# A change to a kernel

A Trainium2 kernel in Tile. Each change is traced through the code before it is run; then its result is given, and at the end why.

## The inputs

From the reference program:

~~~python
D_MODEL = 1024
BATCH = 1
SEQ = 256
DEPTH = 2
CTX_LEN = 256
GRID_W = 64
HEAD_DIM = 64
ATTN_WIDTH = D_MODEL // 2
N_HEADS = ATTN_WIDTH // HEAD_DIM
N_KV_HEADS = N_HEADS // 4
WINDOW = 128
ATTN_BLOCK = 128
ROPE_BASE = 10000.0
POOL_WINDOWS = (2, 4, 8, 16)
POOL_WIDTH = D_MODEL // 4
POOL_GROUP = POOL_WIDTH // 4
RET_HEADS = 4
RET_WIDTH = D_MODEL // 4
RET_DV = RET_WIDTH // RET_HEADS
RET_DK = RET_DV // 2
RET_CHUNK = 128
MIX_WIDTH = ATTN_WIDTH + POOL_WIDTH + RET_WIDTH
IN_SPLITS = (ATTN_WIDTH, N_KV_HEADS * HEAD_DIM, N_KV_HEADS * HEAD_DIM, POOL_WIDTH,
             RET_HEADS * RET_DK, RET_HEADS * RET_DK, RET_WIDTH, RET_WIDTH)
IN_WIDTH = ATTN_WIDTH + 2 * N_KV_HEADS * HEAD_DIM + POOL_WIDTH + 2 * RET_HEADS * RET_DK + 2 * RET_WIDTH
FFN_DIM = ((8 * D_MODEL // 3 + 127) // 128) * 128
N_EXPERTS = 8
TOP_K = 2
LN_EPS = 1e-5
NEG_INF = -1e30
kernel_name = "hybrid_flow_block"
_drawn_inputs = setup_inputs
def setup_inputs(seed: int = 0) -> dict:
    key = jax.random.key(seed)
    ks = jax.random.split(key, 32)
    f32 = jnp.float32
    def nrm(k, shape, s):
        return jax.random.normal(k, shape, f32) * s
    beta = (8.0 * DEPTH) ** -0.25
    nd, nm = (DEPTH + 1) // 2, DEPTH // 2
    base_decay = jnp.log(1.0 - 2.0 ** (-5.0 - jnp.arange(RET_HEADS, dtype=f32)))
    D = D_MODEL
    return {
        "x": nrm(ks[0], (BATCH, SEQ, D), 1.0),
        "c": nrm(ks[1], (BATCH, D), 1.0),
        "ctx": nrm(ks[2], (BATCH, CTX_LEN, D), 1.0),
        "c_ctx": nrm(ks[3], (D,), 1.0),
        "w_mod": nrm(ks[4], (DEPTH, D, 6 * D), D ** -0.5),
        "b_mod": nrm(ks[5], (DEPTH, 6 * D), 0.02),
        "w_in": nrm(ks[6], (DEPTH, D, IN_WIDTH), D ** -0.5),
        "attn_sink": nrm(ks[7], (DEPTH, N_HEADS), 0.5),
        "pool_w": nrm(ks[8], (DEPTH, len(POOL_WINDOWS), POOL_GROUP, POOL_GROUP), POOL_GROUP ** -0.5),
        "pool_scale": 1.0 + nrm(ks[9], (DEPTH, POOL_WIDTH), 0.1),
        "ret_log_decay_fwd": base_decay[None, :] * jnp.exp(nrm(ks[10], (DEPTH, RET_HEADS), 0.1)),
        "ret_log_decay_bwd": base_decay[None, :] * jnp.exp(nrm(ks[11], (DEPTH, RET_HEADS), 0.1)),
        "w_out": nrm(ks[12], (DEPTH, MIX_WIDTH, D), beta * MIX_WIDTH ** -0.5),
        "ln1_g": 1.0 + nrm(ks[13], (DEPTH, D), 0.02),
        "ln1_b": nrm(ks[14], (DEPTH, D), 0.02),
        "ln2_g": 1.0 + nrm(ks[15], (DEPTH, D), 0.02),
        "ln2_b": nrm(ks[16], (DEPTH, D), 0.02),
        "ffn_w_gate": nrm(ks[17], (nd, D, FFN_DIM), D ** -0.5),
        "ffn_w_up": nrm(ks[18], (nd, D, FFN_DIM), D ** -0.5),
        "ffn_w_down": nrm(ks[19], (nd, FFN_DIM, D), beta * FFN_DIM ** -0.5),
        "moe_router": nrm(ks[20], (nm, D, N_EXPERTS), D ** -0.5),
        "moe_w_gate": nrm(ks[21], (nm, N_EXPERTS, D, FFN_DIM), D ** -0.5),
        "moe_w_up": nrm(ks[22], (nm, N_EXPERTS, D, FFN_DIM), D ** -0.5),
        "moe_w_down": nrm(ks[23], (nm, N_EXPERTS, FFN_DIM, D), beta * FFN_DIM ** -0.5),
    }
def setup_inputs(seed=0):
    import zlib
    import numpy as np
    out = dict(_drawn_inputs(seed))
    spreads = {}
    factors = {'attn_sink': 64.0, 'pool_scale': 3.067, 'ret_log_decay_bwd': 2.844}
    for name, (base, spread) in spreads.items():
        noise = np.random.default_rng([zlib.crc32(name.encode()), seed]).standard_normal(out[name].shape)
        drawn = base * np.exp(spread * noise) if base else spread * noise
        out[name] = __import__('jax').numpy.asarray(drawn.astype(out[name].dtype))
    for name, factor in factors.items():
        out[name] = (out[name] * factor).astype(out[name].dtype)
    return out
~~~

## The kernel

This version passes the check below. Parts that the changes do not touch are left out, as marked.

~~~python
import math
from contextlib import ExitStack
from itertools import chain
import numpy as np
import concourse.bass as bass
import concourse.tile as tile
from concourse import mybir
from concourse.bass import ds
import concourse._compat as _compat
def _warn_once_fixed(msg, *args, **kwargs):
    pass
_compat.warn_once_per_call_stack = _warn_once_fixed
# ... lines 13 to 17 left out
OP = mybir.AluOpType
AX = mybir.AxisListType
ET = mybir.EngineType
PSUM = bass.MemoryType.PSUM
D = 1024
T = 256
NT = 512
L = 2
KT = 8
FT = 22
E = 8
HD = 64
# ... lines 30 to 43 left out
def _constants():
# ... lines 45 to 65 left out
    for m in range(128):
        d = m % HD
        pos = (t // 64 if d < HD // 2 else t % 64).astype(np.float32)
# ... lines 69 to 78 left out
    put("before", np.where(p[:, None] < p[None, :], 1.0, 0.0))
    put("ones", 1.0)
    put("slots", np.arange(128)[None, :])
# ... lines 82 to 88 stand in the diff
def _band():
    a = np.zeros((T, 4, T), np.float32)
    for g, w in enumerate(WINDOWS):
# ... lines 92 to 99 left out
def prep(x, c, ctx, c_ctx, w_mod, b_mod, w_in, attn_sink, pool_w, pool_scale, ret_log_decay_fwd,
# ... lines 101 to 122 left out
    rows = np.concatenate([np.concatenate(q), a(512, 1024)])
# ... lines 124 to 127 left out
    vec = []
# ... lines 129 to 160 left out
        self.on = True
# ... lines 162 to 167 left out
    def after(self, ap, write, eng=None):
        lo, hi, p = self.span(ap)
        t = 0.0
        for l, h, q, w, e, end in self.seen.get(ap.name, ()):
# ... lines 172 to 227 left out
        self.eng, self.name, self.pace = eng, name, pace
# ... lines 229 to 237 left out
    live = [[g, ()] for g in streams]
# ... lines 239 to 273 left out
def run(gen):
    for _ in gen:
        pass
def build(tc, a, dbg=None):
    nc = tc.nc
    pace = Pace()
    V, S, G, P, Y = (Engine(e, n, pace) for e, n in
                     ((nc.vector, "V"), (nc.scalar, "S"), (nc.gpsimd, "G"), (nc.tensor, "P"), (nc.sync, "D")))
    es = ExitStack()
    con = es.enter_context(tc.tile_pool(name="con", bufs=1))
    banks = ExitStack()
    scope = {"ps": banks.enter_context(tc.tile_pool(name="ps", bufs=8, space=PSUM))}
    es.enter_context(tc.manual_schedule())
    def bank(name="b"):
# ... lines 288 to 296 left out
    XT = con.tile([128, KT, NT], F32, name="XT")
# ... lines 298 to 304 left out
    MOD = [con.tile([128, 48, 2], F32, name=f"MOD{l}") for l in range(L)]
    NSINK = con.tile([128, L, 8], F32, name="NSINK")
    CNTI = con.tile([128, 4, E], I32, name="CNTI")
    RAW = [con.tile([128, 2048], F32, name=f"raw{i}") for i in range(2)]
# ... lines 309 to 313 left out
    def vec(l, off, n):
        return VEC[:, l * _VL + off:l * _VL + off + n]
# ... lines 316 to 322 left out
        P.matmul(out, lhsT=sh, rhs=mh, start=start, stop=False)
        P.matmul(out, lhsT=sh, rhs=ml, start=False, stop=False)
        P.matmul(out, lhsT=sl, rhs=mh, start=False, stop=stop)
# ... lines 326 to 336 left out
    order = weave([a["wib"][0, i] for i in range(4)], mods(0, 1) + mods(0, 2), WEAVE0)
# ... lines 338 to 343 left out
    pos = {"load": 0, "split": 0, "use": 0, "w": 0, "piece": 0, "held": False}
    slots = {}
# ... lines 346 to 372 left out
    def pump(ahead=1):
# ... lines 374 to 391 left out
    def turn(kind):
        i = pos["use"]
        return i < len(order) and order[i][0] == kind
# ... lines 395 to 410 left out
    def gemv(l, p, late=None):
# ... lines 412 to 429 left out
        V.tensor_tensor(MOD[l][:, 16 * p:16 * p + 16].rearrange("p (j t) i -> p j t i", j=4),
                        tv[:, :, :, 0:2],
                        vec(l, 16 * p, 16).rearrange("p (j t) -> p j t", j=4)[:, :, :, None].to_broadcast([128, 4, 4, 2]),
                        OP.add)
        yield ()
    def gemvs(l, *ps_, late=None):
        for p in ps_:
            yield from gemv(l, p, late if p == ps_[-1] else None)
    def half(name):
        return con.tile([128, T], F32, name=name, tag="half", bufs=2)
    def tmp(name):
        return scope["tmp"].tile([128, NT], F32, name=name, tag="w")
    def scales(l, which, g=None, b=None):
        sh, sc = (MOD[l][:, 8 * c:8 * c + 8] for c in ((0, 1) if which == 1 else (3, 4)))
        g2 = con.tile([128, KT, 2], F32, name=f"G{l}{which}")
        b2 = con.tile([128, KT, 2], F32, name=f"B{l}{which}")
        V.tensor_scalar(g2, sc, 1.0, None, op0=OP.add)
        V.tensor_tensor(b2, g2, b[:, :, None].to_broadcast([128, KT, 2]), OP.mult)
# ... lines 448 to 454 left out
        V.tensor_scalar(ag, vec(l, o, 8), ALPHA, None, op0=OP.mult)
        V.tensor_scalar(ab, vec(l, o + 8, 8), ALPHA, None, op0=OP.mult)
        return ag, ab
    def residual(l, chunk, f, b, h):
        s = tokens(h)
        V.scalar_tensor_tensor(XT[:, f, s], b, MOD[l][:, 8 * chunk + f, h:h + 1], XT[:, f, s], op0=OP.mult, op1=OP.add)
    def stats(k, h, st):
# ... lines 462 to 465 left out
        else:
            G.tensor_tensor(sq, XT[:, k, s], XT[:, k, s], OP.mult)
        yield (sq,)
        j = k % 2
        P.matmul(st[32 * j:32 * j + 32, :T], lhsT=ones32, rhs=XT[:, k, s], start=k < 2, stop=k >= KT - 2)
        P.matmul(st[64 + 32 * j:96 + 32 * j, :T], lhsT=ones32, rhs=sq, start=k < 2, stop=k >= KT - 2)
    def spread(red, n, outs):
        h = n // 2
        nt = red.shape[1]
        w = con.tile([128, nt, n], F32, name="w", tag=f"sp{n}", bufs=2)
        m_, q_ = red[:, :, :h], red[:, :, h:]
        V.tensor_tensor(w[:, :, :h], m_, m_, OP.mult)
        V.tensor_tensor(w[:, :, h:], q_, w[:, :, :h], OP.subtract)
        V.tensor_scalar(w[:, :, h:], w[:, :, h:], 0.0, None, op0=OP.max)
        S.activation(w[:, :, h:], w[:, :, h:], AF.Sqrt, bias=eps)
        V.reciprocal(w[:, :, h:], w[:, :, h:])
        V.tensor_tensor(w[:, :, :h], m_, w[:, :, h:], OP.mult)
# ... lines 483 to 498 left out
    def warm(func):
        S.activation(dummy, eps, func)
    def norm(st, out):
        s = half("ssb")
        S.activation(s, st[:, :T], AF.Copy)
        yield (s,)
        b = bank()
        for j in range(2):
            P.transpose(b[:, 128 * j:128 * j + 128], s[:, 128 * j:128 * j + 128], IDENT)
        red = con.tile([128, 2, 2], F32, name="red", tag="red", bufs=2)
        V.reduce_sum(red, b[:, :T].rearrange("p (j v h r) -> p j v h r", v=2, h=2, r=32)[:, :, :, :, 0], axis=AX.X)
        rm = bank()
        yield from spread(red, 2, [(rm[:, :T], rm[:, T:])])
        out.append((rm[:, :T], rm[:, T:]))
        yield ()
    def apply_norm(k, h, nm):
        xk = XT[:, k:k + 2, tokens(h)]
        rs, mr = (x[:, None, :].to_broadcast([128, 2, T]) for x in nm)
        V.tensor_tensor(xk, xk, rs, OP.mult)
        V.tensor_tensor(xk, xk, mr, OP.subtract)
    def keep(k, h, ag, ab):
        xk = XT[:, k, tokens(h)]
        S.activation(xk, xk, AF.Identity, bias=ab[:, k:k + 1], scale=ag[:, k:k + 1])
    def modulate(k, h, gb, slot=None):
        pair = con.tile([128, 2, T], F32, name="pair", tag=f"pair{h if slot is None else slot}", bufs=1)
        for i in range(2):
            S.activation(pair[:, i], XT[:, k + i, tokens(h)], AF.Identity, scale=gb[0][:, k + i, h:h + 1],
                         bias=gb[1][:, k + i, h:h + 1])
# ... lines 527 to 541 left out
    def open_mixer(l):
        M = ExitStack()
        at = M.enter_context(tc.tile_pool(name=f"at{l}", bufs=1))
        scope["tmp"] = M.enter_context(tc.tile_pool(name=f"tm{l}", bufs=8 - l))
# ... lines 546 to 552 left out
        l, at = t["l"], t["at"]
# ... lines 554 to 594 left out
        return all(x in t["have"] for x in n)
# ... lines 596 to 638 left out
        l, at = t["l"], t["at"]
# ... lines 640 to 643 left out
        sb, pe_, nms = {}, {}, {}
# ... lines 645 to 753 left out
        l, at = t["l"], t["at"]
# ... lines 755 to 758 left out
        red = at.tile([128, 8 - 4 * l, 4], F32, name="hred")
# ... lines 760 to 805 left out
        sp = spread(red, 4, outs)
# ... lines 807 to 824 left out
        parts = [(n, st) for st in range(2 - t["l"]) for n in "pra"]
# ... lines 826 to 878 left out
    at = t0["at"]
# ... lines 880 to 930 left out
    accs = [bank() for _ in range(6)]
# ... lines 932 to 1025 left out
    sts, done = [None, None], [0, 0]
# ... lines 1027 to 1031 left out
    scope["tmp"] = Fs.enter_context(tc.tile_pool(name="tmf", bufs=4))
    def norm_and_feed(h, sts, gb):
        nms = []
# ... lines 1035 to 1046 left out
    def gate_up(w, bs, h, n):
        for i in range(2):
            for k in range(KT):
                c = slice(256 * k + 128 * i, 256 * k + 128 * i + 128)
                s = slice(T * h, T * h + n)
                if i == 0 and k % 2 == 0:
                    yield (HL[:, k:k + 2, s],)
                mm3(bs[i][:, s], w[0][:, c], w[1][:, c], HH[:, k, s], HL[:, k, s], k == 0, k == KT - 1)
            yield ()
    ws, bs = [], []
# ... lines 1057 to 1096 left out
    def down(out, m, f, w, s):
        c = slice(1024 * (f % 2) + 128 * m, 1024 * (f % 2) + 128 * m + 128)
        h1, h0 = hs[f]
        mm3(out, w[0][:, c], w[1][:, c], h1[:, s], h0[:, s], f in (0, FL), f in (FL - 1, FT - 1))
# ... lines 1101 to 1103 left out
        bs = [bank() for _ in range(KT)]
# ... lines 1105 to 1131 left out
    sts, done = [None, None], [0, 0]
    accs = []
# ... lines 1134 to 1144 left out
        accs.extend(bank() for _ in range(3))
# ... lines 1146 to 1160 left out
        nms = []
# ... lines 1162 to 1171 left out
    RGU = []
# ... lines 1173 to 1175 left out
        RGU.append(rg.enter_context(tc.tile_pool(name="rg", bufs=1)).tile([128, 4096], F32, name="rgu0"))
# ... lines 1177 to 1184 left out
    YT = XT[:, :, T:]
# ... lines 1186 to 1225 left out
    wr = Bx.enter_context(tc.tile_pool(name="wr", bufs=1))
    RGU.insert(0, wr.tile([128, 4096], F32, name="rgu1"))
    AHEAD = [[wr.tile([128, 2048], F32, name=f"p{u}{i}", tag=f"g{3 * u - 6 + i}") for i in range(3)] for u in (2, 3)]
    RD = RAW
    rt = Bx.enter_context(tc.tile_pool(name="rt", bufs=1))
    FC = FT // 2
    NU = E * FC
    eid = [None] * E
    stream = {}
# ... lines 1235 to 1243 left out
    def load_gu(u):
        if u < NU:
            for c in ((slice(0, 2048), slice(2048, 4096)) if u == NU - 1 else (slice(0, 4096),)):
                Y.dma_start(RGU[u % 2][:, c], src_of(u)[:, c])
    def load_d(u):
        if u < NU:
            Y.dma_start(RD[u % 2], src_of(u)[:, 4096:])
# ... lines 1251 to 1269 left out
    def split_g(u, i, parts=1):
        if u < NU:
            q = (2 * part.get(u, u) + i) % 3
            n = 2048 // parts
            for j in range(parts):
                c = slice(n * j, n * j + n)
                split(RGU[u % 2][:, 2048 * i:2048 * i + 2048][:, c], GHI[q][:, c], GLO[q][:, c])
                yield ("rest",)
            if i == 1 and not stream:
                load_gu(u + 2)
    def split_d(u, parts=1, eng=None):
        if u < NU:
            n = 2048 // parts
            for j in range(parts):
                c = slice(n * j, n * j + n)
                split(RD[u % 2][:, c], DHI[u % 2][:, c], DLO[u % 2][:, c], eng)
                yield ("rest",)
            load_d(u + 2)
    load_first(1, d=False)
    Dp.close()
    sp = Dp.enter_context(tc.tile_pool(name="sp", bufs=1, side="right"))
    SP = sp.tile([128, 3072], F32R, name="SP")
    BEFORE, ONES = SP[:, 0:128], SP[:, 128:256]
    V.tensor_copy(BEFORE, cst("before"))
# ... lines 1294 to 1297 left out
    sts, done = [None, None], [0, 0]
    nms = []
# ... lines 1300 to 1315 left out
    def normed():
        yield from sums(0, sts, done)
        yield from norm(sts[0], nms)
# ... lines 1319 to 1321 left out
    def by_token():
# ... lines 1323 to 1345 left out
        LG = rt.tile([128, 2, E], F32, name="LG")
# ... lines 1347 to 1350 left out
    def to_tokens():
        yield from normed()
        yield from by_token()
    merge(pace, pump, to_tokens(), last_out())
    AHEAD.append([con.tile([128, 2048], F32, name=f"p4{i}", tag=t) for i, t in enumerate(("wh0", "wl0", "wh1"))])
    load_first(4)
    LG = box["LG"]
    pace.on = False
# ... lines 1359 to 1361 left out
    def rank(dst, v, n, tmp):
        sh = [128, n, 8, 8]
        gt, eq = (x[:, :64 * n].rearrange("p (n e j) -> p n e j", e=8, j=8) for x in tmp)
        vj = v[:, :, None, :].to_broadcast(sh)
        ve = v[:, :, :, None].to_broadcast(sh)
        V.tensor_tensor(gt, vj, ve, OP.is_gt)
        V.tensor_tensor(eq, vj, ve, OP.is_equal)
        V.tensor_tensor(eq, eq, ex("eless")[:, None].to_broadcast(sh), OP.mult)
        V.tensor_tensor(gt, gt, eq, OP.add)
        V.reduce_sum(dst, gt, axis=AX.X)
    SEL = rt.tile([128, 2, E], F32, name="SEL")
    SELR = rt.tile([128, 2, E], F32R, name="SELR")
    NAT = rt.tile([128, 6, E], F32, name="NAT")
    C0 = con.tile([128, 1], I32, name="C0")
    rank(SEL, LG, 2, (half("gt"), half("eq")))
    V.tensor_scalar(SELR, SEL, 2.0, None, op0=OP.is_lt)
    SEL = SELR.bitcast(F32)
    box["lo"]()
    b = bank()
    P.matmul(b[:, :E], lhsT=BEFORE, rhs=SELR[:, 0], start=True, stop=True)
    P.matmul(b[:, E:3 * E], lhsT=ONES, rhs=SELR[:, 0:1].to_broadcast([128, 2, E]), start=True, stop=False)
    P.matmul(b[:, E:2 * E], lhsT=BEFORE, rhs=SELR[:, 1], start=False, stop=False)
    P.matmul(b[:, 2 * E:3 * E], lhsT=ONES, rhs=SELR[:, 1], start=False, stop=True)
# ... lines 1385 to 1388 left out
    OS = [sp.tile([128, T], F32R, name=f"os{i}") for i in range(3)]
# ... lines 1390 to 1392 left out
    HT = [SP[:, 2048 + 512 * i:2560 + 512 * i].rearrange("p (v n) -> p v n", v=2) for i in range(2)]
    OGS = sp.tile([128, 2, 2, 128], F32R, name="og")
    OG = [OGS[:, :, n] for n in range(2)]
    XE = [XE2[:, 0], XE2[:, 1], XE3]
    YE = XE3.rearrange("p k v q -> p (k v q)").rearrange("p (j v n) -> p j v n", j=2, v=2)
    banks.close()
    ps8 = Bx.enter_context(tc.tile_pool(name="ps8", bufs=1, space=PSUM))
    BK = [ps8.tile([128, 512], F32, name=f"bk{i}") for i in range(8)]
    count = {"ye": 0, "ht": 0}
    KEPT = [half("kept") for _ in range(2)]
    HX = [t[:, i] for t in (con.tile([128, 2, T], F32, name="hx", tag=f"pair{j}", bufs=1) for j in range(2)) for i in range(2)]
    def one_hot(n, pos, og=None):
        og = OG[n] if og is None else og
# ... lines 1406 to 1420 stand in the diff
                for v, src in ((0, TH), (1, TL)):
# ... lines 1422 to 1432 stand in the diff
            P.matmul(bb[0][:, 128 * i:128 * i + 128], lhsT=og[:, i], rhs=IDR, start=True, stop=True)
        V.tensor_copy(OS[x], bb[0])
        for i in range(2):
            P.matmul(bb[1][:, 0:2], lhsT=og[:, i], rhs=gates[:, i], start=i == 0, stop=i == 1)
        V.tensor_copy(GS[x][:, 0:2], bb[1][:, 0:2])
        V.tensor_tensor(GS[x][:, 2:3], GS[x][:, 0:1], GS[x][:, 1:2], OP.add)
        yield
    def halves(*bs):
        return lambda i: (bs[i % len(bs)][:, :T], bs[i % len(bs)][:, T:], bs[i % len(bs)])
    def gate_up(u, x, ks, b=None):
        if b is None:
            b = BK[4 + 2 * (u % 2)]
        for k in ks:
            q = (2 * part.get(u, u) + k // 4) % 3
            c = slice(512 * (k % 4), 512 * (k % 4) + 512)
            mm3(b, XE[x][:, k, 0], XE[x][:, k, 1], GHI[q][:, c], GLO[q][:, c], k == 0, k == KT - 1)
    def swi(u):
        b = BK[4 + 2 * (u % 2)]
        h = HX[2 * (u % 2)]
        S.activation(h, b[:, :256], AF.Silu)
        V.tensor_tensor(h, h, b[:, 256:], OP.mult)
    def flips(u):
        b = BK[4 + 2 * (u % 2)]
        h = HX[2 * (u % 2)]
        for i in range(2):
            P.transpose(b[:, 128 * i:128 * i + 128], h[:, 128 * i:128 * i + 128], IDENT)
        ht = HT[count["ht"] % 2]
        count["ht"] += 1
        split(b[:, :256], ht[:, 0], ht[:, 1])
        return ht
    def accs(s):
        return BK[2 * (s % 2):2 * (s % 2) + 2]
    def down_to(acc, w, ht, c):
        for kk in range(2):
            for hf in range(2):
                sl = slice(1024 * kk + 512 * hf, 1024 * kk + 512 * hf + 512)
                mm3(acc[hf], ht[:, 0, 128 * kk:128 * kk + 128], ht[:, 1, 128 * kk:128 * kk + 128],
                    DHI[w][:, sl], DLO[w][:, sl], c == 0 and kk == 0, c == FC - 1 and kk == 1)
    def down_e(u, ht):
        s, c = divmod(u, FC)
        down_to(accs(s), u % 2, ht, c)
    def weighted(acc, x, ye=None):
        if ye is None:
            ye = YE[:, count["ye"] % 2]
            count["ye"] += 1
# ... lines 1478 to 1483 stand in the diff
        for j, (b_, x, hf) in enumerate(todo):
            ye = yes[j]
            for k2 in range(2):
                b = bs[k2]
                for kk in range(2):
                    k = 2 * k2 + kk
# ... lines 1490 to 1571 stand in the diff
            self.parts = 128 // m
            self.nk = KT // self.parts
            self.h, self.ht = h[:, :T // self.parts], ht[:, :2 * m]
        def gate_up(self, gu, ks, b):
            m, n = self.m, self.parts
            b = b[:, :NT // n].rearrange("p (i n) -> p i n", i=2)
            for k in ks:
                w = gu[k // 4][:, 512 * (k % 4):512 * (k % 4) + 512].rearrange("p (i h n) -> p h i n", i=2, h=n)
                for j in range(n):
                    P.matmul(b[m * j:m * j + m], lhsT=self.xs(k)[:, :m], rhs=w[:, j], start=k == 0, stop=k == KT - 1)
        def swish(self, b):
            n = T // self.parts
            S.activation(self.h, b[:, :n], AF.Silu)
            V.tensor_tensor(self.h, self.h, b[:, n:2 * n], OP.mult)
        def turn(self, b):
# ... lines 1587 to 1597 left out
        def down(self, rows, c):
            m, n = self.m, self.parts
            w = min(D // n, 512)
            for kk in range(2):
                for o in range(0, D, w):
# ... lines 1603 to 1612 stand in the diff
        ye = XE2[:, 0].rearrange("p k v q -> p (k v q)")[:, 1024:].rearrange("p (v n) -> p v n", v=2)
        follow = REPEAT if again else FOLLOW
        def out(u):
            f.down(first_d(u), u)
# ... lines 1617 to 1655 left out
    def beside_first(m):
        area = halves(BK[0], BK[1])
# ... lines 1658 to 1660 left out
        og = SP[:, 2048:2688].rearrange("p (i q) -> p i q", i=2)
        for i in range(2):
            for j, (s, w) in enumerate(((1, 128), (1, 128), (2, 64))):
                V.tensor_scalar(og[:, i, 128 * j:128 * j + w], cst("slots")[:, :w], 128.0 * (j % 2) + 1.0, pos_of(s)[:, i],
                                op0=OP.add, op1=OP.is_equal)
        yield
        for k in range(KT):
            for v, src in ((0, TH), (1, TL)):
                for i in range(2):
                    P.matmul(BK[v][:, :320], lhsT=src[:, i, 128 * k:128 * k + 128], rhs=og[:, i], start=i == 0, stop=i == 1)
                for j, x in enumerate((XE[1][:, k, v], XE3[:, k, v], XS[:, k, v])):
# ... lines 1672 to 1674 left out
                    else:
                        S.activation(x, o, AF.Copy)
            yield
        for j in range(2):
            yield from gather_out(1 + j, og[:, :, 128 * j:128 * j + 128], gates_of(1), area(0))
# ... lines 1680 to 1689 stand in the diff
                            cst("slots")[:, None, :m].to_broadcast([128, 128 // m, m]), 1.0, pos[:, i], op0=OP.add,
                            op1=OP.is_equal)
    def gather_few(area, m):
        for k2 in range(KT // 2):
            b = area(k2)
            for kk in range(2):
                for v, src in ((0, TH), (1, TL)):
                    for i in range(2):
                        k = 2 * k2 + kk
                        P.matmul(b[:, 128 * kk + 64 * v:128 * kk + 64 * v + m], lhsT=src[:, i, 128 * k:128 * k + 128],
# ... lines 1700 to 1706 stand in the diff
        n = 1 + len(few)
        units = []
        for c in range(FC):
            units.append((0, c))
            units += [(1 + i // FC, i % FC) for i in range(len(few) * c, len(few) * c + len(few))]
        stream.update({u0 + i: (([s] + few)[j], c) for i, (j, c) in enumerate(units)})
        end = u0 + len(units)
        part.update({u0 + n * c: u0 + c for c in range(FC)})
        nxt = s + 1 + len(few)
        x = nxt % 2
        side = []
        def swish(b, h):
            w = h.shape[1]
            S.activation(h, b[:, :w], AF.Silu)
            V.tensor_tensor(h, h, b[:, w:2 * w], OP.mult)
# ... lines 1722 to 1731 left out
        def few_in(u, ks):
            f.gate_up((RGU[u % 2][:, :2048], RGU[u % 2][:, 2048:]), ks, BK[4])
            if ks[-1] == KT - 1:
                load_gu(u + 2)
                f.swish(BK[4])
# ... lines 1737 to 1743 stand in the diff
                yield
                for j in range(0, parts, 2):
# ... lines 1746 to 1769 stand in the diff
                    for i in range(2):
                        P.matmul(b[:, v], lhsT=src[:, i, 128 * k:128 * k + 128], rhs=OGS[:, i], start=i == 0, stop=i == 1)
                S.activation(XE3[:, k], b[:, :, 1], AF.Copy)
                xk = XL[k // 4][:, k % 4, :m]
                V.tensor_copy(xk, b[:, 0, 0, :m])
                V.tensor_tensor(xk, xk, b[:, 1, 0, :m], OP.add)
# ... lines 1776 to 1782 stand in the diff
            if side:
                try:
# ... lines 1785 to 1793 stand in the diff
            for xe, b, _ in here:
                gate_up(u, xe, range(0, 4), b)
            few_in(u + 1, range(0, KT))
            if len(few) == 2 and c == FC // 2:
                from_stash(m)
            for xe, b, _ in here:
                if xe == 2:
                    f.turn(BK[4][:, T:])
                gate_up(u, xe, range(4, 8), b)
                swish(b, HX[1 + xe])
# ... lines 1804 to 1818 stand in the diff
            down_to(HEAVY[0][2], u % 2, hts[0], c)
# ... lines 1820 to 1826 stand in the diff
                side.append(gather_few(lambda i: BK[6 + i % 2][:, :T], m))
            if c < FC - 1:
                run(split_g(u + n, 1, 2))
# ... lines 1830 to 1871 stand in the diff
    IDR = sp.tile([128, 128], F32R, name="IDR")
    def pos_of(s):
        return (POSN if s == 0 else POSM)[:, :, s:s + 1]
    def gates_of(s):
        return GH[:, :, s]
# ... lines 1877 to 1882 left out
    turn = rt.tile([128, E], F32, name="turn")
    BP = rt.tile([128, 6, E], F32, name="BP")
    many = rt.tile([128, E], F32, name="many")
    few = rt.tile([128, 1], F32, name="few")
# ... lines 1887 to 1892 left out
        V.tensor_tensor(CNT[:, 0], NAT[:, 4], cst("first"), OP.add)
# ... lines 1894 to 1937 left out
    def tokens_of(s):
        return nc.values_load(C0[0:1, 0:1] if s == 0 else CNTI[0:1, 0, s:s + 1], engines=mybir.ALL_ENGINES,
                              min_val=0, max_val=T)
    number = {0: tokens_of(0)}
# ... lines 1942 to 1956 left out
    for s in range(1, E):
        eid[s] = nc.values_load(CNTI[0:1, 1, s:s + 1], engines=[ET.SP], min_val=0, max_val=E - 1)
    for s in (1, 3, 5):
        for i in range(2):
            lookup[FC * s + 1 + i] = nc.values_load(CNTI[0:1, 2 + i, s:s + 1], engines=[ET.SP], min_val=0, max_val=NU - 1)
# ... lines 1962 to 2008 stand in the diff
def kernel(**inputs):
    import concourse.bacc as _bacc
    from concourse.bass_utils import run_bass_kernel_spmd as _run
# ... lines 2012 to 2023 left out
~~~

## The check

Each version is built for the chip and then run in the instruction-level simulator with its race detector on. The run must end, and the outputs must be finite and agree with the reference within bounds. A version can fail by a data race, a semaphore race, a deadlock, NaN or inf, wrong values, a read of memory that it has not written, or a refusal by the build. The simulator fills memory that was never written with NaN and refuses most reads of bytes that still belong to an earlier tile. Tile gives a tile its slot at its first write; tiles of one tag take their slots in the order in which the code first writes them, while other ready work may be reordered; a deadlock over slots is found when the kernel is built. The race detector takes semaphore waits and drains, with what follows from them, as order. Queue order serves between TensorE's matmuls and transposes, except in the row-tile case below; on another engine it does not order a compute instruction's write after an earlier compute instruction's read, whatever the distance. It also counts as data races, when nothing orders them, two engines on one PSUM bank and 32-partition quadrant, reads included; two matmuls from different row tiles of one tiling mode into one bank and quadrant; and two Pool instructions in which different Q7 cores both read or both write the same 16 partitions, the cores being counted from each operand's start partition. A wait on an engine's compute instruction covers its earlier compute instructions. Most reads of SBUF or PSUM bytes last written under another tensor's name are refused, padding included.

## Change 1, to the kernel above

~~~diff
--- before.py
+++ after.py
@@ -82,7 +82,7 @@
     e = np.arange(8)
     put("eless", (e[None, :] < e[:, None]).astype(np.float32).reshape(1, 64))
     put("eidx", e[None, :])
-    order = np.array([[0, 1, 2, 3, 4, 5, 6, 7], [0, 1, 7, 6, 2, 3, 4, 5], [0, 1, 7, 2, 6, 3, 4, 5], [0, 1, 7, 2, 6, 3, 5, 4]])
+    order = np.array([[0, 1, 2, 3, 4, 5, 6, 7], [0, 1, 7, 6, 4, 2, 3, 5], [0, 1, 7, 2, 6, 3, 4, 5], [0, 1, 7, 2, 6, 3, 5, 4]])
     put("order", np.diff(order, axis=0, prepend=0).reshape(1, 32))
     put("first", np.where(e == 0, 1024.0, 0.0)[None, :])
     return ca, cb, cc
@@ -1406,15 +1406,19 @@
         for i in range(2):
             V.tensor_scalar(og[:, i], cst("slots"), 128.0 * n + 1.0, pos[:, i], op0=OP.add, op1=OP.is_equal)
         return og
-    def gather(n, pos, gates, x, area):
-        if n == 0:
-            one_hot(n, pos)
-            yield
-        yield from gather_in(n, x, area)
-        yield from gather_out(x, OG[n], gates, area(KT // 2))
-    def gather_in(n, x, area, ks=range(KT // 2)):
-        og = OG[n]
-        for k2 in ks:
+    def gather(s, few, area):
+        one_hot_of(s, few)
+        yield
+        yield from gather_in(s % 2, area)
+        yield from gather_out(s % 2, OG[0], gates_of(s), area(KT // 2))
+    def one_hot_of(s, few):
+        if few:
+            one_hot_few(pos_of(s), 64)
+        else:
+            one_hot(0, pos_of(s))
+    def gather_in(x, area):
+        og = OG[0]
+        for k2 in range(KT // 2):
             bb = area(k2)
             for kk in range(2):
                 k = 2 * k2 + kk
@@ -1422,11 +1426,7 @@
                     for i in range(2):
                         P.matmul(bb[kk][:, 128 * v:128 * v + 128], lhsT=src[:, i, 128 * k:128 * k + 128],
                                  rhs=og[:, i], start=i == 0, stop=i == 1)
-            if len(bb) == 3:
-                S.activation(XE[x][:, 2 * k2:2 * k2 + 2], bb[2].rearrange("p (k v q) -> p k v q", k=2, v=2), AF.Copy)
-            else:
-                for kk in range(2):
-                    S.activation(XE[x][:, 2 * k2 + kk], bb[kk].rearrange("p (v q) -> p v q", v=2), AF.Copy)
+            S.activation(XE[x][:, 2 * k2:2 * k2 + 2], bb[2].rearrange("p (k v q) -> p k v q", k=2, v=2), AF.Copy)
             yield
     def gather_out(x, og, gates, bb):
         for i in range(2):
@@ -1478,6 +1478,13 @@
         S.activation(ye[:, 0], acc, AF.Copy, scale=GS[x][:, 2:3])
         V.scalar_tensor_tensor(ye[:, 1], acc, GS[x][:, 2:3], ye[:, 0].bitcast(F32), op0=OP.mult, op1=OP.subtract)
         return ye
+    def add_rows(k, b, last):
+        if last:
+            for kk in range(2):
+                residual(1, 5, k + kk, b[:, T * kk:T * kk + T], 0)
+            done[0] += 2
+        else:
+            V.tensor_tensor(YT[:, k:k + 2], YT[:, k:k + 2], b.rearrange("p (k t) -> p k t", k=2), OP.add)
     def scatter_of(todo, bs, last=False):
         yes = [weighted(b, x) for b, x, hf in todo[:2]]
         yield
@@ -1490,82 +1497,32 @@
                     for v in range(2):
                         P.matmul(b[:, T * kk:T * kk + T], lhsT=ye[:, v, 128 * k:128 * k + 128], rhs=OS[x],
                                  start=v == 0, stop=v == 1)
-                if last:
-                    for kk in range(2):
-                        residual(1, 5, 4 * hf + 2 * k2 + kk, b[:, T * kk:T * kk + T], 0)
-                    done[0] += 2
-                else:
-                    yv = YT[:, 4 * hf + 2 * k2:4 * hf + 2 * k2 + 2]
-                    V.tensor_tensor(yv, yv, b.rearrange("p (k t) -> p k t", k=2), OP.add)
+                add_rows(4 * hf + 2 * k2, b, last)
                 if k2 == 1 and j + 2 < len(todo):
                     yes.append(weighted(*todo[j + 2][:2]))
                 yield
-    def scatter(s):
-        return scatter_of([(b, s % 2, hf) for hf, b in enumerate(accs(s))], (BK[5], BK[7]), s + 1 == E)
-    def drain(s):
-        u = FC * s + FC - 1
-        x = (s + 1) % 2
-        run(split_g(u + 1, 0, 2))
-        swi(u)
-        gate_up(u + 1, x, range(0, 4))
-        run(split_g(u + 1, 1, 2))
-        ht = flips(u)
-        gate_up(u + 1, x, range(4, 6))
-        down_e(u, ht)
-        sc = scatter(s)
-        next(sc)
-        gate_up(u + 1, x, range(6, 8))
-        run(sc)
-        swi(u + 1)
-        run(split_g(u + 2, 0, 2))
-        run(split_d(u + 1))
-    def segment(places):
-        side = []
-        first, last = places[0], places[-1]
-        def aside(c):
-            if side:
-                try:
-                    next(side[0])
-                    if c >= 9:
-                        run(side[0])
-                except StopIteration:
-                    side.pop(0)
-        for s in places:
-            x = s % 2
-            for c in range(FC):
-                u = FC * s + c
-                if s == first and c == 0:
-                    if s == 1:
-                        run(split_g(u, 0, 2))
-                        gate_up(u, x, range(0, 4))
-                        run(split_g(u, 1, 2))
-                        gate_up(u, x, range(4, 8))
-                        run(split_d(u, 2))
-                    continue
-                if s > first or c > 1 or s == 1:
-                    run(split_g(u, 0, 2))
-                    swi(u - 1)
-                gate_up(u, x, range(0, 4))
-                run(split_g(u, 1, 2))
-                rows = split_d(u, 2)
-                next(rows)
-                ht = flips(u - 1)
-                aside(c)
-                gate_up(u, x, range(4, 8))
-                run(rows)
-                down_e(u - 1, ht)
-                if c == 0:
-                    side.append(scatter(s - 1))
-                if c == 2 and s + 1 < E:
-                    side.append(gather(0, pos_of(s + 1), gates_of(s + 1), (s + 1) % 2, halves(BK[5], BK[7])))
-                if c == 7 and s + 1 == E:
-                    for f in range(KT):
-                        G.tensor_scalar(YT[:, f], YT[:, f], MOD[1][:, 40 + f, 0:1], None, op0=OP.mult)
-                        G.tensor_tensor(XT[:, f, :T], XT[:, f, :T], YT[:, f], OP.add)
-        for g in side:
-            run(g)
-        if last + 1 < E:
-            drain(last)
+    def finish(act, turn, outer, scatter):
+        nms.clear()
+        sts[:], done[:] = [None, None], [0, 0]
+        spare = [BK[4], BK[6]]
+        scope["bank"] = lambda: spare[0] if spare.reverse() is None else None
+        def last_rows_out():
+            act()
+            turn()
+            warm(AF.Sqrt)
+            outer()
+            for _ in scatter():
+                yield ()
+        pace.on = True
+        merge(pace, pump, normed(), last_rows_out())
+        pace.on = False
+        del scope["bank"]
+        OUT = RGU[NU % 2][:, :KT * T].rearrange("p (k t) -> p k t", k=KT)
+        for k in range(0, KT, 2):
+            apply_norm(k, 0, nms[0])
+            for i in (k, k + 1):
+                S.activation(OUT[:, i], XT[:, i, :T], AF.Identity, bias=vec(1, 72 + i, 1), scale=vec(1, 64 + i, 1))
+            nc.sync.dma_start(a["out"][:, k:k + 2], OUT[:, k:k + 2])
     class Few:
         def __init__(self, m, xs, h, ht, outs):
             self.m, self.xs, self.outs = m, xs, outs
@@ -1603,10 +1560,20 @@
                     j = o * n // D
                     P.matmul(self.outs[o // w if n == 1 else 0][m * j:m * j + m, :w], lhsT=self.ht[:, m * kk:m * kk + m],
                              rhs=rows[:, D * kk + o:D * kk + o + w], start=c == 0 and kk == 0, stop=c == FC - 1 and kk == 1)
-        def to_tokens(self, ye, j, c, b):
+        def to_tokens(self, ye, j, c, b, x=0):
             p = slice(self.m * j, self.m * j + self.m)
             for v in range(2):
-                P.matmul(b, lhsT=ye[p, v, 128 * c:128 * c + 128], rhs=OS[0][p], start=v == 0, stop=v == 1)
+                P.matmul(b, lhsT=ye[p, v, 128 * c:128 * c + 128], rhs=OS[x][p], start=v == 0, stop=v == 1)
+        def scatter(self, acc, x, bs, last):
+            ye = weighted(acc[:, :D // self.parts], x)
+            yield
+            for k2 in range(KT // 2):
+                b = bs[k2 % 2]
+                for kk in range(2):
+                    j, c = divmod(2 * k2 + kk, self.nk)
+                    self.to_tokens(ye, j, c, b[:, T * kk:T * kk + T], x)
+                add_rows(2 * k2, b, last)
+                yield
     def first_place(m, again, side):
         f = Few(m, lambda k: HX[k // 2][:, 128 * (k % 2):128 * (k % 2) + 128], sil.rearrange("p k n -> p (k n)"), KEPT[0],
                 BK[2:4])
@@ -1680,10 +1647,83 @@
     XS = XE2[:, 0].rearrange("p k v q -> p (k v q)")[:, :1024].rearrange("p (k v q) -> p k v q", k=KT, v=2)
     XL = [HX[1].rearrange("p (k q) -> p k q", q=64), sil.rearrange("p k n -> p (k n)").rearrange("p (k q) -> p k q", q=64)]
     HEAVY = ((1, BK[6], BK[0:2]), (2, BK[7], BK[2:4]))
-    def from_stash(m):
+    def from_stash(m, xs=XS):
         for i in range(2):
             k4 = slice(4 * i, 4 * i + 4)
-            V.tensor_tensor(XL[i][..., :m], XS[:, k4, 0, :m].bitcast(F32), XS[:, k4, 1, :m].bitcast(F32), OP.add)
+            V.tensor_tensor(XL[i][..., :m], xs[:, k4, 0, :m].bitcast(F32), xs[:, k4, 1, :m].bitcast(F32), OP.add)
+    def places(todo, side):
+        kinds = dict(todo)
+        before = []
+        def few_of(u):
+            return Few(64, lambda k: XL[k // 4][:, k % 4], HX[2 * (u % 2)], HX[2 * (u % 2)][:, 128:], accs(u // FC)[:1])
+        def bank_of(u):
+            return BK[4 + 2 * (u % 2)]
+        def inner(u, ks):
+            if kinds[u // FC]:
+                few_of(u).gate_up((RGU[u % 2][:, :2048], RGU[u % 2][:, 2048:]), ks, bank_of(u))
+            else:
+                gate_up(u, (u // FC) % 2, ks)
+        def act(u):
+            if kinds[u // FC]:
+                few_of(u).swish(bank_of(u))
+            else:
+                swi(u)
+        def turn(u):
+            if kinds[u // FC]:
+                few_of(u).turn(bank_of(u)[:, T:])
+            else:
+                before.append(flips(u))
+        def outer(u):
+            s, c = divmod(u, FC)
+            if kinds[s]:
+                few_of(u).down(RD[u % 2], c)
+                load_d(u + 2)
+            else:
+                down_to(accs(s), u % 2, before.pop(), c)
+        def scatter(s):
+            last = s + 1 == E
+            if kinds[s]:
+                return few_of(FC * s).scatter(accs(s)[0], s % 2, (BK[5], BK[7]), last)
+            return scatter_of([(b, s % 2, hf) for hf, b in enumerate(accs(s))], (BK[5], BK[7]), last)
+        def aside(n):
+            for _ in range(n):
+                while side and next(side[0], side) is side:
+                    side.pop(0)
+        u0 = FC * todo[0][0]
+        for s, few in todo:
+            for c in range(FC):
+                u = FC * s + c
+                if few and c == 0:
+                    from_stash(64, XE[s % 2])
+                if not few:
+                    run(split_g(u, 0, 2))
+                if u > u0:
+                    act(u - 1)
+                inner(u, range(0, 4))
+                if not few:
+                    run(split_g(u, 1, 2))
+                    rows = split_d(u, 2)
+                    next(rows)
+                if u > u0:
+                    turn(u - 1)
+                aside(2 if c < 9 else 8)
+                inner(u, range(4, 8))
+                if not few:
+                    run(rows)
+                if u > u0:
+                    outer(u - 1)
+                if few:
+                    load_gu(u + 2)
+                if u > u0 and c == 0:
+                    side.append(scatter(s - 1))
+                if c == 1 and s + 1 < E:
+                    side.append(gather(s + 1, kinds[s + 1], halves(BK[5], BK[7])))
+                if c == 7 and s + 1 == E:
+                    for f in range(KT):
+                        G.tensor_scalar(YT[:, f], YT[:, f], MOD[1][:, 40 + f, 0:1], None, op0=OP.mult)
+                        G.tensor_tensor(XT[:, f, :T], XT[:, f, :T], YT[:, f], OP.add)
+        aside(100)
+        finish(lambda: act(NU - 1), lambda: turn(NU - 1), lambda: outer(NU - 1), lambda: scatter(E - 1))
     def one_hot_few(pos, m):
         for i in range(2):
             V.tensor_scalar(OG[0][:, i].rearrange("p (j q) -> p j q", q=m),
@@ -1700,7 +1740,7 @@
                                  rhs=OG[0][:, i, :m], start=i == 0, stop=i == 1)
             S.activation(XS[:, 2 * k2:2 * k2 + 2, :, :m], b.rearrange("p (k v q) -> p k v q", k=2, v=2)[..., :m], AF.Copy)
             yield
-    def group(s, few, m):
+    def group(s, few, m, then):
         u0 = FC * s
         f = Few(m, lambda k: XL[k // 4][:, k % 4], HX[0], HX[0][:, 128:], (BK[5],))
         parts, nk = f.parts, f.nk
@@ -1737,7 +1777,10 @@
         def few_out(u):
             f.down(RD[u % 2], units[u - u0][1])
             load_d(u + 2)
-        def first_few():
+        def keep_few():
+            for i in range(4 // parts):
+                S.activation(KEPT[i], BK[5][:, T * i:T * i + T], AF.Copy)
+        def kept_few(bs):
             ye = OG[1]
             for c in range(nk):
                 weighted(KEPT[c // 2][:, 128 * (c % 2):128 * (c % 2) + 128], 0, ye)
@@ -1746,24 +1789,26 @@
                     if j:
                         yield
                     for i in range(2):
-                        f.to_tokens(ye, j + i, 0, BK[6 + i][:, :T])
+                        f.to_tokens(ye, j + i, 0, bs[i][:, :T])
                     for i in range(2):
                         y = YT[:, nk * (j + i) + c]
-                        V.tensor_tensor(y, y, BK[6 + i][:, :T], OP.add)
+                        V.tensor_tensor(y, y, bs[i][:, :T], OP.add)
             yield
+        def hand_over():
+            yield from kept_few((BK[6], BK[7]))
             yield from gather_out(0, OG[0], gates_of(few[1]), (BK[6][:, :T], BK[7][:, :T]))
-            one_hot(0, pos_of(nxt))
+            one_hot_of(nxt, then)
+        run(split_g(u0, 0, 2))
         if s == 1:
-            run(split_g(u0, 0, 2))
             one_hot_few(pos_of(few[0]), m)
             from_stash(m)
-            gate_up(u0, 1, range(0, 4), BK[6])
-            run(split_g(u0, 1, 2))
-            load_gu(u0 + 2)
-            gate_up(u0, 1, range(4, 8), BK[6])
-            swish(BK[6], HX[2])
-            run(split_d(u0))
-        else:
+        gate_up(u0, 1, range(0, 4), BK[6])
+        run(split_g(u0, 1, 2))
+        load_gu(u0 + 2)
+        gate_up(u0, 1, range(4, 8), BK[6])
+        swish(BK[6], HX[2])
+        run(split_d(u0))
+        if s > 1:
             for k in range(KT):
                 b = BK[k % 6].rearrange("p (v n q) -> p v n q", v=2, n=2)
                 for v, src in ((0, TH), (1, TL)):
@@ -1776,7 +1821,7 @@
             run(gather_out(2, OG[1], gates_of(s), (BK[0][:, :T], BK[1][:, T:])))
         run(gather_out(0, OG[0], gates_of(few[0]), (BK[4][:, T:], BK[5][:, T:])))
         if len(few) == 1:
-            one_hot(0, pos_of(nxt))
+            one_hot_of(nxt, then)
         else:
             one_hot_few(pos_of(few[1]), m)
         def aside():
@@ -1785,9 +1830,6 @@
                     next(side[0])
                 except StopIteration:
                     side.pop(0)
-        sc = scatter_of([(b, xe, hf) for xe, _, bs in HEAVY for hf, b in enumerate(bs)],
-                        (BK[6], BK[7]) if len(few) == 2 else (BK[4], BK[7]))
-        gn = gather_in(0, x, halves(BK[0], BK[1]), range(2 * len(few) - 2, 4))
         for c in range(FC):
             u = u0 + c * n
             here = HEAVY if c else HEAVY[1:]
@@ -1804,15 +1846,14 @@
             few_out(u + 1)
             if len(few) == 2:
                 if c == FC // 2:
-                    for i in range(4 // parts):
-                        S.activation(KEPT[i], BK[5][:, T * i:T * i + T], AF.Copy)
+                    keep_few()
                 few_in(u + 2, range(0, 4))
                 hts = turned()
                 few_in(u + 2, range(4, 8))
                 if c == FC - 3:
-                    side.append(gather_in(0, x, halves(BK[6], BK[7]), range(0, 2)))
+                    side.append(gather_in(x, halves(BK[6], BK[7])))
                 if c == FC // 2:
-                    side.append(first_few())
+                    side.append(hand_over())
                 aside()
             else:
                 hts = turned()
@@ -1820,7 +1861,8 @@
             if len(few) == 2:
                 f.turn(BK[4][:, T:])
             aside()
-            run(split_g(u + n, 0, 2))
+            if c < FC - 1:
+                run(split_g(u + n, 0, 2))
             down_to(HEAVY[1][2], u % 2, hts[1], c)
             aside()
             if c == 2 and len(few) == 2:
@@ -1830,42 +1872,24 @@
             else:
                 for g in side:
                     run(g)
-                next(sc)
             if len(few) == 2:
                 few_out(u + 2)
             if c < FC - 1:
                 load_gu(u + n + 2)
                 run(split_d(u + n))
-        pieces = chain(split_g(end, 1, 4), split_d(end, 4), split_g(end + 1, 0, 4))
-        for g in (gn, sc, gn, sc):
-            next(g, None)
-            next(pieces)
-        load_gu(end + 2)
-        run(gn)
-        ks = 0
-        for _ in sc:
-            next(pieces, None)
-            if ks < KT:
-                gate_up(end, x, range(ks, ks + 2))
-                ks += 2
-        ye = weighted(BK[5][:, :D // parts], 0, YE[:, 0, :, :D // parts])
-        if ks < KT:
-            gate_up(end, x, range(ks, KT))
-        for k2 in range(4):
-            b = BK[6 + k2 % 2] if len(few) == 2 else BK[4 + 3 * (k2 % 2)]
-            for kk in range(2):
-                f.to_tokens(ye, (2 * k2 + kk) // nk, (2 * k2 + kk) % nk, b[:, T * kk:T * kk + T])
-            yv = YT[:, 2 * k2:2 * k2 + 2]
-            V.tensor_tensor(yv, yv, b.rearrange("p (k t) -> p k t", k=2), OP.add)
-        run(pieces)
-        run(gather_out(x, OG[0], gates_of(nxt), (BK[5][:, :T], BK[5][:, T:])))
-        if nxt in (3, 5):
-            one_hot(1, pos_of(nxt))
-            one_hot_few(pos_of(nxt + 1), m)
-        swi(end)
-        for v in range(u0, end):
-            del stream[v]
+        stream.clear()
         part.clear()
+        if len(few) == 1:
+            run(gather_in(x, halves(BK[6], BK[7])))
+        sc = scatter_of([(b, xe, hf) for xe, _, bs in HEAVY[::-1 if x else 1] for hf, b in enumerate(bs)], (BK[5], BK[7]))
+        keep_few()
+        next(sc)
+        rest = chain(sc, kept_few((BK[5], BK[7])), gather_out(x, OG[0], gates_of(nxt), (BK[5][:, :T], BK[5][:, T:])))
+        if then is not None:
+            return [rest]
+        run(rest)
+        one_hot(1, pos_of(nxt))
+        one_hot_few(pos_of(nxt + 1), m)
     POSN = NAT[:, 0:2]
     POSM = rt.tile([128, 2, E], F32, name="POSM")
     GH = rt.tile([128, 2, E, 2], F32R, name="GH")
@@ -1962,47 +1986,28 @@
     for u in (FC, FC + 1):
         load_gu(u)
         load_d(u)
-    number.update({s: tokens_of(s) for s in (1, 3, 5)})
+    number.update({s: tokens_of(s) for s in (1, 3, 4, 5)})
     with tc.If(number[1] > 128) as c1:
         with tc.If(number[3] > 64) as c2:
-            group(1, [2], 64)
             with tc.If(number[3] > 128) as c3:
-                group(3, [4], 64)
+                group(1, [2], 64, None)
                 with tc.If(number[5] > 128) as c5:
-                    group(5, [6], 64)
+                    group(3, [4], 64, None)
+                    places([(7, False)], group(5, [6], 64, False))
                 with c5.Else():
-                    segment([5, 6])
+                    places([(s, False) for s in (5, 6, 7)], group(3, [4], 64, False))
             with c3.Else():
-                segment([3, 4, 5, 6])
+                places([(s, False) for s in (3, 4, 5, 6, 7)], group(1, [2], 64, False))
         with c2.Else():
-            with tc.If(number[3] > 32) as c4:
-                group(1, [2, 3], 64)
-            with c4.Else():
-                group(1, [2, 3], 32)
-            segment([4, 5, 6])
+            with tc.If(number[4] > 64) as c8:
+                places([(s, False) for s in (4, 5, 6, 7)], group(1, [2, 3], 64, False))
+            with c8.Else():
+                with tc.If(number[3] > 32) as c4:
+                    places([(s, s in (4, 7)) for s in (4, 5, 6, 7)], group(1, [2, 3], 64, True))
+                with c4.Else():
+                    places([(s, s in (4, 7)) for s in (4, 5, 6, 7)], group(1, [2, 3], 32, True))
     with c1.Else():
-        segment([1, 2, 3, 4, 5, 6])
-    segment([7])
-    sts, done = [None, None], [0, 0]
-    nms = []
-    spare = [BK[4], BK[6]]
-    scope["bank"] = lambda: spare[0] if spare.reverse() is None else None
-    def last_rows_out():
-        u = NU - 1
-        swi(u)
-        ht = flips(u)
-        warm(AF.Sqrt)
-        down_e(u, ht)
-        for _ in scatter(E - 1):
-            yield ()
-    pace.on = True
-    merge(pace, pump, normed(), last_rows_out())
-    OUT = RGU[NU % 2][:, :KT * T].rearrange("p (k t) -> p k t", k=KT)
-    for k in range(0, KT, 2):
-        apply_norm(k, 0, nms[0])
-        for i in (k, k + 1):
-            S.activation(OUT[:, i], XT[:, i, :T], AF.Identity, bias=vec(1, 72 + i, 1), scale=vec(1, 64 + i, 1))
-        nc.sync.dma_start(a["out"][:, k:k + 2], OUT[:, k:k + 2])
+        places([(s, False) for s in range(1, E)], [])
     Bx.close()
     Dp.close()
     es.close()
~~~

### Trace

1. Hunks, in order.
- `order` row 1 becomes `[0,1,7,6,4,2,3,5]`.
- `gather`, `gather_in` and `one_hot_of`: always `OG[0]`, all four `k2` trips, one copy from `bb[2]`.
- `add_rows` is factored out, writing `YT` or calling `residual`.
- `scatter`, `drain` and `segment` are removed. `finish` moves the tail (`BK[4]`/`BK[6]`, `OUT`) into every branch.
- `Few.to_tokens` gains `x`; `Few.scatter` is new.
- `from_stash` gains `xs`; `places` is new, with few-token places in `HX[0]`/`HX[2]`, `XL`, `accs(s)[0]`.
- `group` gains `then`, `keep_few`, `kept_few`, `hand_over`, a new prologue and a deferred tail `rest` on `BK[5]`/`BK[7]`.
- New `If` tree, with `number[4]`.

2. Builder constraints.
- Is `bb[2]` always there? Both `gather_in` callers pass `halves(...)`, a 3-tuple.
- Does `kinds[s + 1]` exist? Every `todo` runs contiguously to 7, and `s + 1 < E` guards the lookup.
- `nms` and `sts` are cleared in place, so the closure `normed` sees them.
- With m=64, parts=2, the two row tiles in `Few.scatter` never meet in one bank: `divmod(2*k2+kk, 4)` gives j=0 for k2=0,1 and j=1 for k2=2,3.
- `BK[5]` passes from j=0 to j=1 only after the VectorE `add_rows` read, which the next matmul waits for.
- `kept_few` gives each j of a pair its own bank, `bs[i]`.

3. Weight stream across `group` into `places`. Take `group(1,[2])`: u0=11, n=2, end=33.
- The prologue loads gu(13). `few_in(u+1)` loads 14, 16, …, 34.
- `load_gu(u+n+2)` for c<10 loads 15, …, 33. Both 33 and 34 are in flight.
- Down weights: `split_d(11)` loads 13, `split_d(u+2)` reaches `load_d(33)`, and `few_out(32)` loads 34.
- `stream.clear()` comes after these loads. `places` then runs `split_g(33,1)` with `stream` empty, which loads 35.
- In a following `group`, `stream` is full, so the explicit `load_gu(u0 + 2)` is the single load.
- For n=3: end=44, `few_in(43)` loads 45, and `few_in(42)` loads 44.
- `src_of` and lines 1894 to 1937 and 1942 to 1956 are left out.

4. Is `YE` clobbered while deferred? `YE` views `XE3`, which is `XE[2]`, last read by `gate_up` at c=10.
- `next(sc)` writes slots 0 and 1 after that read.
- `weighted(*todo[j+2])` follows the last matmul on `yes[j]` and reuses that same slot.
- A following `group` rewrites `XE3` only after `run(rest)`, which closes this.

5. Does `rest` finish before its banks are reused? Yield counts: `sc` 8, `kept_few` 5 (m=64, nk=4) or 5 (m=32, nk=2), `gather_out` 1. That is 14, at 2 per unit, so it finishes at c=6.
- Normal place, x=1 (nxt=3, 5, 7): `accs` is `BK[2:4]`. The first `outer(u0)` comes at c=1.
- `HEAVY[::-1]` puts `BK[2]`, `BK[3]` first, so both are already read in `next(sc)`.
- With x=0 (nxt=4), `BK[0]`, `BK[1]` are read first, and `accs(4)` is exactly those.
- The other pair is read at yields 2 and 4 (c=0, c=1), a whole place before `accs(s+1)` writes it.
- `keep_few()` empties `BK[5]` before the first `sc` matmul, which comes after the first yield.

6. Are `OS`/`GS` overwritten too early? The final `gather_out(x, …)` in `rest` is chained after `sc` (slots 1, 2) and `kept_few` (slot 0), so the old contents are consumed first.
- The gather for s+1, appended at c=1, queues behind `rest`. Its `one_hot_of` therefore rewrites `OG[0]` only after that `gather_out` has read it.
- Its 6 yields run at c=7, 8 (4 yields) and c=9 (8 allowed), before the next place's c=0.
- In steady state, scatter(s-1) takes 5 yields from c=1 and then gather takes 6. `OS[(s+1)%2]` is rewritten after scatter(s-1) has used it.

7. Two-few groups. Does `gather_in(x=0)` overwrite the stash? `XS` lies in `XE2[:, 0]`, which is `XE[0]`.
- `from_stash` reads it at c=5. `gather_in` is appended at c=8, so the write comes later.
- Is `OG[0]` ready by then? `hand_over` is appended at c=5 ahead of it in `side`, and ends with `one_hot_of(nxt, then)`.
- Are `KEPT` reads finished before the second `keep_few`? The `aside` calls drain `hand_over` by c=7, before `for g in side: run(g)` at c=10.
- The gather uses `BK[6]`/`BK[7]` at the `aside` points after `turned()`, where the old range(0,2) gather also ran. `turned` is left out.

8. Few place s=4, u=44.
- `from_stash(64, XE[0])` reads `[..., :64]` of a full 128-column gather. `one_hot_few(pos,64)` duplicates the slots, so columns 0:64 hold slots 1..64.
- `XL[0]` is `HX[1]`, disjoint from `HX[0]`/`HX[2]`.
- h is `HX[:, :128]` and ht is `HX[:, 128:256]`. The bank holds gate/up in `[:256]` and the turn in `[T:]`.
- `outs[0]` is `BK[0]`, quadrants 0-1 for j=0 and 2-3 for j=1, with w=512. Each has `start` at c=0, kk=0.
- `OS[x][p]` and `GS[x]` come from the duplicated one-hot, so partitions 64:128 carry the same tokens.
- `rest` has read `BK[0]` before `outer(44)`.

9. Transition few(4) to normal(5), u=54 and 55.
- `load_gu(56)` follows `inner(54, 4..8)`.
- At u=55, `split_d(55)` reads `RD[1]` and loads 57. `outer(54)` reads `RD[0]` raw, then loads 56. No slot is reloaded before its reader.
- `inner(55)` writes `BK[6]` while `turn(54)` uses `BK[4]`.

10. Transition normal(6) to few(7), u=76 and 77.
- `split_g(76,1)` loaded 78 and `split_g(75,1)` loaded 77.
- `outer(76)` pops `flips(76)` and reads `DHI[0]`, already split.
- `act(77)` writes `HX[2]`; `swi(76)` used `HX[0]`.
- At u=87, `load_gu(89)` is skipped (NU=88).
- `OUT` is `RGU[0]`, last read by `inner(86)`, a dependency on the same tile.

11. Is 64 enough for places 4 and 7?
- Under row 1, places 2..7 hold ranks 7, 6, 4, 2, 3, 5. Place 4 is rank 4 and place 7 is rank 5.
- `c8.Else` means count(rank 4) ≤ 64, so rank 5 also fits, if ranks descend by count as places 2 and 3 holding 7 and 6 imply.
- `number[3]` is still rank 6.
- The sums check: places 5 and 6 (ranks 2 and 3) must fit 128, which the old tree equally needed under `segment([4,5,6])`.
- The row selector is left out.

12. The c=7 fold of `YT` at s=7. Have all earlier `YT` additions been issued?
- After `group(5,…)`, `rest` adds to `YT` in yields 1 to 13. Yields 13 and 14 fall at c=6, and the fold comes at the end of c=7, leaving one unit of margin.
- In ordinary cases scatter(6) ends by c=3.
- `finish` alternates `BK[4]`/`BK[6]`, the same sequence against `act`/`turn` on `BK[6]` that the tail had. `sums` and `merge` are left out. The few `turn` keeps its result in `HX[2]`.

13. Weighing. No printed line yields a fault. The riskiest new access is `down_to(accs(s), …)` overwriting a heavy accumulator while `rest` is pending; `HEAVY[::-1 if x else 1]` with `next(sc)` closes it. The residual risk lies in `finish` allocating `half`, `red` and `sp2` tiles inside `If` branches, in one more live register, and in the unseen selector. The forecast is a pass.

Verdict before the run: it passes the check (chance of passing: 66 in 100).

### Result

The version deadlocked.

~~~text
DeadlockException: Deadlock detected!
Tile sq_14202 (needed by I-14203, InstActivation from kernel.py::232) is waiting for a slot of tag 'half' of pool 'con' (bufs=2); all of that tag's slots are held by kept_6530, kept_6531.
If the tiles on a line above must be live at the same time, raise bufs= for their tag or give some of them another tag.
  line 2024, in kernel: with tile.TileContext(nc) as tc:
~~~

## Trying a fix

Step 13 names the place, `finish` allocating `half` tiles inside `If` branches, but forecasts a pass. `sq_14202`, needed by I-14203, wants a slot of tag 'half' in pool 'con'; bufs=2, and `kept_6530`, `kept_6531` are the two tiles of `KEPT`. The change calls `finish` from `places` in every branch, while sibling branches traced later still use `KEPT` in `keep_few` and `kept_few`, so its last accessors come after the first `finish`. The old tail stood after the whole tree.

~~~diff
--- before.py
+++ after.py
@@ -437,4 +437,6 @@
             yield from gemv(l, p, late if p == ps_[-1] else None)
     def half(name):
+        if "half" in scope:
+            return scope["half"]()
         return con.tile([128, T], F32, name=name, tag="half", bufs=2)
     def tmp(name):
@@ -1507,4 +1509,6 @@
         spare = [BK[4], BK[6]]
         scope["bank"] = lambda: spare[0] if spare.reverse() is None else None
+        held = KEPT[:]
+        scope["half"] = lambda: held[0] if held.reverse() is None else None
         def last_rows_out():
             act()
@@ -1517,5 +1521,5 @@
         merge(pace, pump, normed(), last_rows_out())
         pace.on = False
-        del scope["bank"]
+        del scope["bank"], scope["half"]
         OUT = RGU[NU % 2][:, :KT * T].rearrange("p (k t) -> p k t", k=KT)
         for k in range(0, KT, 2):
~~~

Inside `finish`, `half` hands out the two `KEPT` tiles in turn, with the same shape and the same rotation of two, so no slot is requested and no space is added. `kept_few` has finished by c=6, and Tile orders each rewrite after the earlier reads. `sq` likely comes from `half`, on a left-out line. The main risk is a second fault hidden behind the build failure, such as `red` or `sp2` tiles in branches, registers, or a race in `places`. Chance of passing: 66 in 100.

The patched version passed the check.

The run confirms that the build no longer stops and that the check passes; the patched version was not run on a chip. The patch cures the fault: every branch keeps its own `finish`, and the rotation over two buffers stays. It gives up only separate tiles for the tail. That `sq` comes from `half` was a guess at a left-out line, which the pass bears out. `red` and `sp2` needed no mending.

## Why change 1 failed

A tag has as many slots as its `bufs`, and a slot is free only after the last accessor of the tile that holds it; a tile written before an `If` and used inside it keeps its slot until that `If` ends. The order of the run inside one branch does not count. Before the change, `normed()` ran after the `If` tree and `segment([7])`, when no use of `KEPT` was left, so the tail's `half` tiles could take its slots.

The objection comes from the build's slot allocation. Within one branch `KEPT` is dead at `finish`.

On a chip. The build stops while the instructions are being ordered, so no program exists and nothing reaches a chip.

The trace in hindsight. Step 13 named the place and left it untraced: "The residual risk lies in `finish` allocating `half`, `red` and `sp2` tiles inside `If` branches". Its sentence "No printed line yields a fault" is false. For `finish`, step 12 looked at its banks and at `HX[2]`, and rested on "the same sequence" that "the tail had". Step 7 followed the reads and writes of `KEPT` without asking which tag holds it.

Three printed places gave the count: `tag="half", bufs=2` in `half`, `KEPT = [half("kept") for _ in range(2)]` before the tree, and `s = half("ssb")` in `norm`, reached through `normed()`. Of the tags that step 13 lists, `half` alone was at fault: the patched version still allocates `red` and `sp2` tiles inside the branches and passes.

The yield counts of step 5 (8 + 5 + 1 = 14) and the load indices of step 3 hold on recount.

To carry over. When code that allocates tagged tiles moves from after an `If` tree into its branches, count for each tag the tiles written before the tree and still used inside it, sibling branches included, or after it. Check that `bufs` leaves a slot for that request.
